# A change to a kernel

A Trainium2 kernel in Tile. Each change is traced through the code before it is run; then its result is given, and at the end why.

## The inputs

From the reference program:

~~~python
D_MODEL = 2048
BATCH = 1
SEQ = 256
DEPTH = 1
CTX_LEN = 256
GRID_W = 64
ATTN_HEADS = 8
ATTN_HEAD_DIM = 64
ATTN_VALUE_DIM = 2 * ATTN_HEAD_DIM
ATTN_WIDTH = ATTN_HEADS * ATTN_VALUE_DIM
QK_WIDTH = 2 * ATTN_HEADS * ATTN_HEAD_DIM
ROPE_THETA = 10000.0
Q_BLOCK = 128
POOL_WINDOWS = (2, 4, 8, 16)
POOL_GROUPS = len(POOL_WINDOWS)
POOL_WIDTH = D_MODEL // 2
POOL_GROUP_DIM = POOL_WIDTH // POOL_GROUPS
N_BRANCHES = 2
D_FF = 4 * D_MODEL
EPS = 1e-6
Q_OFF = 0
K_OFF = Q_OFF + QK_WIDTH
V_OFF = K_OFF + QK_WIDTH
P_OFF = V_OFF + ATTN_WIDTH
G_OFF = P_OFF + POOL_WIDTH
IN_WIDTH = G_OFF + N_BRANCHES * D_MODEL
kernel_name = "hybrid_diffattn_pool_dit_layer"
_drawn_inputs = setup_inputs
def setup_inputs(seed: int = 0) -> dict:
    key = jax.random.key(seed)
    ks = jax.random.split(key, 24)
    f32 = jnp.float32
    def nrm(k, shape, scale):
        return jax.random.normal(k, shape, f32) * scale
    return {
        "x": nrm(ks[0], (BATCH, SEQ, D_MODEL), 1.0),
        "c": nrm(ks[1], (BATCH, D_MODEL), 1.0),
        "ctx": nrm(ks[2], (BATCH, CTX_LEN, D_MODEL), 1.0),
        "c_ctx": nrm(ks[3], (D_MODEL,), 1.0),
        "w_mod": nrm(ks[4], (DEPTH, D_MODEL, 6 * D_MODEL), D_MODEL ** -0.5),
        "b_mod": nrm(ks[5], (DEPTH, 6 * D_MODEL), 0.02),
        "norm_attn_w": 1.0 + nrm(ks[6], (DEPTH, D_MODEL), 0.1),
        "w_in": nrm(ks[7], (DEPTH, D_MODEL, IN_WIDTH), D_MODEL ** -0.5),
        "q_norm_w": 1.0 + nrm(ks[8], (DEPTH, ATTN_HEAD_DIM), 0.1),
        "k_norm_w": 1.0 + nrm(ks[9], (DEPTH, ATTN_HEAD_DIM), 0.1),
        "lambda_q1": nrm(ks[10], (DEPTH, ATTN_HEAD_DIM), 0.1),
        "lambda_k1": nrm(ks[11], (DEPTH, ATTN_HEAD_DIM), 0.1),
        "lambda_q2": nrm(ks[12], (DEPTH, ATTN_HEAD_DIM), 0.1),
        "lambda_k2": nrm(ks[13], (DEPTH, ATTN_HEAD_DIM), 0.1),
        "subln_w": 1.0 + nrm(ks[14], (DEPTH, ATTN_VALUE_DIM), 0.1),
        "pool_w": nrm(ks[15], (DEPTH, POOL_GROUPS, POOL_GROUP_DIM, POOL_GROUP_DIM), POOL_GROUP_DIM ** -0.5),
        "pool_scale": 1.0 + nrm(ks[16], (DEPTH, POOL_WIDTH), 0.1),
        "w_a_up": nrm(ks[17], (DEPTH, ATTN_WIDTH, D_MODEL), ATTN_WIDTH ** -0.5),
        "w_b_up": nrm(ks[18], (DEPTH, POOL_WIDTH, D_MODEL), POOL_WIDTH ** -0.5),
        "w_o": nrm(ks[19], (DEPTH, D_MODEL, D_MODEL), D_MODEL ** -0.5),
        "norm_mlp_w": 1.0 + nrm(ks[20], (DEPTH, D_MODEL), 0.1),
        "w_ff1": nrm(ks[21], (DEPTH, D_MODEL, D_FF), D_MODEL ** -0.5),
        "w_ff2": nrm(ks[22], (DEPTH, D_FF, D_MODEL), D_FF ** -0.5),
    }
def setup_inputs(seed=0):
    import zlib
    import numpy as np
    out = dict(_drawn_inputs(seed))
    spreads = {}
    factors = {'q_norm_w': 4.508,
     'k_norm_w': 3.719,
     'lambda_q1': 200.0,
     'lambda_q2': 158.096,
     'lambda_k2': 8.0}
    for name, (base, spread) in spreads.items():
        noise = np.random.default_rng([zlib.crc32(name.encode()), seed]).standard_normal(out[name].shape)
        drawn = base * np.exp(spread * noise) if base else spread * noise
        out[name] = __import__('jax').numpy.asarray(drawn.astype(out[name].dtype))
    for name, factor in factors.items():
        out[name] = (out[name] * factor).astype(out[name].dtype)
    return out
~~~

## The kernel

This version passes the check below. Lines that stand in the diff are not repeated here, as marked.

~~~python
# ... lines 1 to 5 stand in the diff
from concourse import mybir
from concourse._compat import with_exitstack
F32 = mybir.dt.float32
F32R = mybir.dt.float32r
AF = mybir.ActivationFunctionType
ALU = mybir.AluOpType
AX = mybir.AxisListType
P = 128
D = 2048
KT = D // P
T = 256
NH = 8
EPS = 1e-6
LAM0 = 0.8 - 0.6 * math.exp(0.0)
SQ_MAX = 3.39e38
SUM_MAX = 3.385e38
WINDOWS = (2, 4, 8, 16)
PRM = {}
_o = 0
for _n, _w in (("ident", 128), ("c", 16), ("cc", 16), ("bsa", 16), ("bca", 16), ("nw", 16),
               ("pscale", 8), ("subln", 1), ("edge", 60)):
    PRM[_n] = (_o, _o + _w)
    _o += _w
PRM_W = _o
PRQ = {}
_o = 0
for _n, _w in (("cos", 128), ("sin", 128), ("wq", 64), ("wk", 64), ("lq1", 64), ("lk1", 64),
               ("lq2", 64), ("lk2", 64)):
    PRQ[_n] = (_o, _o + _w)
    _o += _w
PRQ_W = _o
@with_exitstack
def layer(ctx: ExitStack, tc, a, out):
    nc = tc.nc
    pool = ctx.enter_context(tc.tile_pool(name="sb", bufs=1))
    psum = ctx.enter_context(tc.tile_pool(name="ps", bufs=8, space=bass.MemoryType.PSUM))
    act, vec, pe, gp = nc.scalar, nc.vector, nc.tensor, nc.gpsimd
    def bank(name):
        return psum.tile([P, 512], F32, tag="ps", name=name)
    def work(name, shape=None, dt=F32):
        return pool.tile(shape or [P, 512], dt, tag="w2", name=name, bufs=7)
    def s16(name, shape, dt=F32):
        return pool.tile(shape, dt, tag="s16", name=name, bufs=7)
    def s8(name, shape, dt=F32):
        return pool.tile(shape, dt, tag="s8", name=name, bufs=2)
    def small(name, n):
        return pool.tile([P, n], F32, tag="sm", name=name, bufs=12)
    def pairtile(name):
# ... lines 54 to 74 stand in the diff
        vec.tensor_sub(lo, src, hi.bitcast(F32))
    def mm3(o, l_hi, l_lo, r_hi, r_lo, start, stop):
# ... lines 77 to 85 stand in the diff
        vec.scalar_tensor_tensor(t, y, -0.5, y, ALU.mult, ALU.mult)
        vec.tensor_mul(t, t, v)
        vec.scalar_tensor_tensor(y, t, 1.5, y, ALU.add, ALU.mult)
        return y
    prm = pool.tile([P, PRM_W], F32, tag="prm", name="prm")
    prq = s8("prq", [P, PRQ_W])
# ... lines 92 to 100 stand in the diff
        return prm[:, lo:hi]
    def pq(name):
        lo, hi = PRQ[name]
        return prq[:, lo:hi]
    ident = pr("ident")
    ones = pool.tile([P, P], F32, tag="ones", name="ones")
    vec.memset(ones, 1.0)
    ebias = pool.tile([P, 1], F32, tag="ebias", name="ebias")
# ... lines 109 to 115 stand in the diff
    vec.memset(cv.bitcast(F32), 0.0)
    silk = sil.rearrange("p a k -> p k a")
    act.copy(cv[:, :, 0:2], silk)
    vec.tensor_sub(cv[:, :, 2:4], silk, cv[:, :, 0:2].bitcast(F32))
    b1 = small("b1", 16)
    vec.tensor_scalar(b1, pr("bca"), 1.0, None, ALU.add)
    tabs = pool.tile([P, 4, 2, 64], F32, tag="tabs", name="tabs")
    wkt = pool.tile([P, 64], F32, tag="wkt", name="wkt")
    vec.tensor_copy(wkt, pq("wk"))
    for i, w in enumerate(("wq", "wk")):
        wv = pq(w)
        for t in range(2):
            vec.tensor_mul(tabs[:, 2 * i, t, :], pq("cos")[:, t * 64:t * 64 + 64], wv)
            so = tabs[:, 2 * i + 1, t, :].rearrange("p (a b f) -> p a b f", a=2, b=2)
            si = pq("sin")[:, t * 64:t * 64 + 64].rearrange("p (a b f) -> p a b f", a=2, b=2)
            wr = wv.rearrange("p (a b f) -> p a b f", a=2, b=2)
            for b in range(2):
                vec.tensor_mul(so[:, :, b, :], si[:, :, b, :], wr[:, :, 1 - b, :])
    lm = work("lm", [P, 2, 64])
    lam2 = small("lam2", 2)
    for i in range(2):
        vec.tensor_mul(lm[:, i, :], pq(f"lq{i + 1}"), pq(f"lk{i + 1}"))
    vec.reduce_sum(lam2, lm, axis=AX.X)
    act.activation(lam2, lam2, AF.Exp)
    nlam = pool.tile([P, 1], F32, tag="nlam", name="nlam")
    vec.tensor_sub(nlam, lam2[:, 1:2], lam2[:, 0:1])
# ... lines 142 to 180 stand in the diff
        ms = small("ms", 16)
        act.copy(ms, pt[:, 0:16])
        m3 = ms.rearrange("p (i c) -> p i c", c=4)
        col = small("col", 8)
        c3 = col.rearrange("p (i c) -> p i c", c=2)
        vec.tensor_add(c3, m3[:, :, 0:2], m3[:, :, 2:4])
        ks = slice(2 * j, 2 * j + 2)
        vec.tensor_add(c3[:, 0:2, :], c3[:, 0:2, :], b1[:, ks].unsqueeze(2).broadcast_to([P, 2, 2]))
# ... lines 189 to 194 stand in the diff
                                  ALU.mult, ALU.add)
            k8 = (2 * j) % 8
            ht = h[j // 4]
            split(ht[:, 0, k8:k8 + 2, :], ht[:, 1, k8:k8 + 2, :], hw)
    def tokens(nt):
        return [(hL, 0), (hL, 1), (hC, 0), (hC, 1)][:nt]
# ... lines 201 to 216 stand in the diff
        act.activation(sq, ps, AF.Square)
        ss = small("qss", 8)
        vec.reduce_sum(ss, sq.rearrange("p (h d) -> p h d", d=64), axis=AX.X)
        vec.tensor_scalar(ss, ss, 1.0 / 64, EPS, ALU.mult, ALU.add)
        r = rsq(ss, 8)
        r3 = raw.rearrange("p (h d) -> p h d", d=64)
        vec.tensor_mul(r3, r3, r.unsqueeze(2).broadcast_to([P, 8, 64]))
        m1 = work("qm1")
        m3 = m1.rearrange("p (h d) -> p h d", d=64)
        if tt < 2:
            vec.tensor_mul(m3, r3, tabs[:, tab, tt, :].unsqueeze(1).broadcast_to([P, 8, 64]))
            m2 = work("qm2")
            for ax in range(2):
                for b in range(2):
                    o = ax * 32 + b * 16
                    i = ax * 32 + (1 - b) * 16
                    vec.tensor_mul(m2.rearrange("p (h d) -> p h d", d=64)[:, :, o:o + 16], r3[:, :, i:i + 16],
                                   tabs[:, tab + 1, tt, o:o + 16].unsqueeze(1).broadcast_to([P, 8, 16]))
# ... lines 235 to 259 stand in the diff
        for name in ("ga", "cm", "sm", "gm"):
            if name == "ga":
                dst, off = ga_bc, 0
            elif name == "gm":
                mods["gm"] = s8("gm_bc", [P, D])
                dst, off = mods["gm"], 0
            else:
                if "sb" not in mods:
                    mods["sb"] = s16("sb", [P, 2, D])
                dst, off = (mods["sb"][:, 0, :], 0) if name == "cm" else (mods["sb"][:, 1, :], 0)
            for half in range(2):
                acc = pool.tile([P, 1024], F32, tag="macc", name="macc", bufs=2)
                gp.memset(acc, 0.0)
                nc.gpsimd.dma_start(acc[0:1, :], a["b_" + name][half])
                for k in range(KT):
                    raw = raw_chunk(a["w_" + name][half, k])
                    vec.scalar_tensor_tensor(acc, raw, sil[:, 0, k:k + 1], acc, ALU.mult, ALU.add)
                    yield
                for q in range(2):
                    ps = bank("late")
                    pe.matmul(ps, ones, acc[:, q * 512:q * 512 + 512], start=True, stop=True)
                    o = dst[:, half * 1024 + q * 512:half * 1024 + q * 512 + 512]
                    if name == "cm":
                        wr = work("nmw")
                        nc.gpsimd.dma_start(wr, a["nmw"][2 * half + q])
                        vec.scalar_tensor_tensor(o, ps, 1.0, wr, ALU.add, ALU.mult)
                    else:
                        act.copy(o, ps)
    late[0] = late_gen()
# ... lines 289 to 307 stand in the diff
    def scores(h, qt):
        pp, mx, sm = [], small("mx", 2), small("sm2", 2)
        bs = []
        for p in range(2):
            ps = bank("sc")
            sl = slice(64 * p, 64 * p + 64)
            pe.matmul(ps, qT[sl, h, qt * P:qt * P + P], kT[sl, h, :], start=True, stop=True)
            vec.reduce_max(mx[:, p:p + 1], ps, axis=AX.X)
            bs.append(ps)
        vec.tensor_scalar(mx, mx, -0.125, None, ALU.mult)
        for p in range(2):
            e = work("e")
            act.activation(e, bs[p], AF.Exp, bias=mx[:, p:p + 1], scale=0.125, accum_out=sm[:, p:p + 1])
            pp.append(e)
        r = small("rs", 2)
        vec.reciprocal(r, sm)
        vec.tensor_mul(r[:, 1:2], r[:, 1:2], nlam)
        vec.tensor_scalar(pp[1], pp[1], r[:, 1:2], None, ALU.mult)
        vec.scalar_tensor_tensor(pp[0], pp[0], r[:, 0:1], pp[1], ALU.mult, ALU.add)
        return pp[0]
    def a_transpose(h, qt, at):
        if qt == 0:
            aTs[h] = pool.tile([P, 4, T], F32, tag="aT", name="aT", bufs=2)
        pt = bank("aTp")
        for i in range(4):
            pe.transpose(pt[:, i * P:i * P + P], at[:, i * P:i * P + P], ident)
        act.copy(aTs[h][:, :, qt * P:qt * P + P], pt.rearrange("p (i t) -> p i t", t=P))
    def av(h):
        if h % 2 == 0:
            ob[h // 2] = bank("ob")
        ps = ob[h // 2]
        for kc in range(4):
            pe.matmul(ps[:, (h % 2) * T:(h % 2) * T + T], v[:, kc, h * P:h * P + P], aTs[h][:, kc, :],
                      start=(kc == 0), stop=(kc == 3))
        if h % 2 == 1:
            osb = work("osb")
            act.copy(osb, ps)
# ... lines 345 to 360 stand in the diff
        for u in units + [None]:
            cur = scores(*u) if u else None
            if prev is not None:
                (h, qt), at = prev
                a_transpose(h, qt, at)
# ... lines 366 to 390 stand in the diff
            s0 = 8 - w // 2
            n1 = w // 2 - 1
            e0 = PRM["edge"][0] + sum(x - 1 for x in WINDOWS[:g]) * 2
            for i in range(2):
                src, oth = work("za", [P, T + 16]), work("zb", [P, T + 16])
                gp.memset(src[:, 0:8], 0.0)
                gp.memset(src[:, T + 8:T + 16], 0.0)
                gp.tensor_copy(src[:, 8:T + 8], u[:, i, :])
                step, n = 1, T + 16
                while step < w:
                    n -= step
                    gp.tensor_add(oth[:, 0:n], src[:, 0:n], src[:, step:step + n])
                    src, oth = oth, src
                    step *= 2
                vec.tensor_mul(src[:, s0:s0 + w // 2], src[:, s0:s0 + w // 2], prm[:, e0:e0 + w // 2])
                if n1:
                    vec.tensor_mul(src[:, s0 + T - n1:s0 + T], src[:, s0 + T - n1:s0 + T],
                                   prm[:, e0 + w // 2:e0 + w // 2 + n1])
                vec.scalar_tensor_tensor(d[:, i * T:i * T + T], src[:, s0:s0 + T], 1.0 / w, u[:, i, :],
                                         ALU.mult, ALU.subtract)
# ... lines 411 to 505 stand in the diff
            vec.scalar_tensor_tensor(yt[:, t, fs], yt[:, t, fs], r2[:, t:t + 1], mods["sb"][:, 1, fs], ALU.mult, ALU.add)
            for kk in range(2):
                pe.transpose(pt[:, kk * T + t * P:kk * T + t * P + P],
                             yt[:, t, kp * T + kk * P:kp * T + kk * P + P], ident)
        k8 = (2 * kp) % 8
        ht = h2[kp // 4]
        split(ht[:, 0, k8:k8 + 2, :], ht[:, 1, k8:k8 + 2, :], pt.rearrange("p (a t) -> p a t", t=T))
    acc = s16("acc", [P, 2, D])
    acts = {}
# ... lines 515 to 521 stand in the diff
                mm3(o, hi[:, sl], lo[:, sl], act_slice(h2, k, 0), act_slice(h2, k, 1),
                    k == 0 and f % 2 == 0, k == KT - 1 and f % 2 == 1)
        at = pairtile("act")
        acts[b] = at
        for i in range(4):
            r = work("relu")
            act.activation(r, bs[i], AF.Relu)
            sq = work("rsq2")
            gp.tensor_mul(sq, r, r)
            split(at[:, 0, 2 * i:2 * i + 2, :], at[:, 1, 2 * i:2 * i + 2, :], sq.rearrange("p (a t) -> p a t", t=T))
    def ff2(b):
# ... lines 533 to 539 stand in the diff
                if b == 0:
                    act.copy(acc[:, t, gs], bs[t])
                elif b < 7:
                    vec.tensor_add(acc[:, t, gs], bs[t], acc[:, t, gs])
                else:
                    o = work("o")
                    vec.tensor_mul(o, bs[t], mods["gm"][:, gs])
                    vec.tensor_add(o, o, acc[:, t, gs])
                    nc.sync.dma_start(out[t * P:t * P + P, gs], o)
    ff1(0)
    for b in range(8):
        if b < 7:
            ff1(b + 1)
        else:
            for g in range(4):
                gs = slice(g * 512, g * 512 + 512)
                for t in range(2):
                    gp.tensor_mul(acc[:, t, gs], acc[:, t, gs], mods["gm"][:, gs])
                    gp.tensor_add(acc[:, t, gs], acc[:, t, gs], x1[:, t, gs])
        ff2(b)
def _xs(w):
    k, n = w.shape
    return w.reshape(k // 256, 2, P, n // 512, 512).transpose(3, 0, 2, 1, 4).reshape(n // 512, k // 256, P, 1024)
def _ws(w):
    k, n = w.shape
    return w.reshape(k // 1024, 8, P, n // P, P).transpose(3, 0, 2, 1, 4).reshape(n // P, k // 1024, P, 1024)
def _ko(w):
    k, n = w.shape
    return w.reshape(k // P, P, n // 1024, 1024).transpose(2, 0, 1, 3)
def _cols(v):
    return v.reshape(-1, P).T
def _layout(inp):
    f = {k: np.asarray(v) for k, v in inp.items()}
    m = {}
    def put(name, arr):
# ... lines 575 to 581 stand in the diff
        put("w_" + n, wm[:, chunk[n]].reshape(4, 4, P, 8, 256).transpose(3, 0, 2, 1, 4).reshape(8, 4, P, 1024))
    for n in ("ga", "cm", "sm", "gm"):
        put("w_" + n, _ko(wm[:, chunk[n]]))
        put("b_" + n, bm[chunk[n]].reshape(2, 1, 1024))
    put("nmw", np.broadcast_to(f["norm_mlp_w"][0].reshape(4, 1, 512), (4, P, 512)))
    wi = f["w_in"][0]
    put("w_q", _xs(wi[:, 0:1024]))
    put("w_k", _xs(wi[:, 1024:2048]))
    put("w_v", _xs(wi[:, 2048:3072]))
# ... lines 591 to 597 stand in the diff
    put("w_ff1", _ko(f["w_ff1"][0]))
    w2 = f["w_ff2"][0].reshape(8, 1024, D)
    put("w_ff2", np.stack([_xs(w2[b]) for b in range(8)]))
    edge = []
    t = np.arange(T)
    for w in WINDOWS:
        cnt = np.clip(t + w // 2, 0, T) - np.clip(t - w // 2, 0, T)
        e = np.float32(w) / cnt.astype(np.float32)
        ee = np.concatenate([e[:w // 2], e[T - (w // 2 - 1):] if w > 2 else e[:0]])
        edge.append(np.concatenate([ee, np.zeros(2 * (w - 1) - len(ee), np.float32)]))
    edge = np.concatenate(edge)
    pc = {"ident": np.eye(P, dtype=np.float32), "c": _cols(f["c"][0]), "cc": _cols(f["c_ctx"]),
          "bsa": _cols(bm[chunk["sa"]]), "bca": _cols(bm[chunk["ca"]]), "nw": _cols(f["norm_attn_w"][0]),
          "pscale": _cols(f["pool_scale"][0]), "subln": f["subln_w"][0][:, None],
          "edge": np.broadcast_to(edge, (P, len(edge)))}
    prm = np.zeros((P, PRM_W), np.float32)
    for n, v in pc.items():
        lo = PRM[n][0]
        prm[:, lo:lo + v.shape[1]] = v
    m["prm"] = prm
    inv = (np.float32(10000.0) ** (-np.arange(0, 32, 2, dtype=np.float32) / np.float32(32))).astype(np.float32)
    row = (t // 64).astype(np.float32)[:, None] * inv[None]
    col = (t % 64).astype(np.float32)[:, None] * inv[None]
    cos = np.concatenate([np.cos(row), np.cos(row), np.cos(col), np.cos(col)], 1)
    sin = np.concatenate([-np.sin(row), np.sin(row), -np.sin(col), np.sin(col)], 1)
    pc = {"cos": cos.reshape(2, P, 64).transpose(1, 0, 2).reshape(P, 128),
          "sin": sin.reshape(2, P, 64).transpose(1, 0, 2).reshape(P, 128),
          "wq": f["q_norm_w"], "wk": f["k_norm_w"], "lq1": f["lambda_q1"], "lk1": f["lambda_k1"],
          "lq2": f["lambda_q2"], "lk2": f["lambda_k2"]}
    prq = np.zeros((P, PRQ_W), np.float32)
    for n, v in pc.items():
        lo, hi = PRQ[n]
        prq[:, lo:hi] = np.broadcast_to(v, (P, hi - lo))
    m["prq"] = prq
    return m
def kernel(**inputs):
    import concourse.bacc as bacc
    from concourse.bass_utils import run_bass_kernel_spmd
    arrays = _layout(inputs)
    nc = bacc.Bacc("TRN2", target_bir_lowering=False, num_devices=1)
    aps = {n: nc.dram_tensor(f"in_{n}_dram", v.shape, mybir.dt.from_np(v.dtype), kind="ExternalInput").ap()
           for n, v in arrays.items()}
    out = nc.dram_tensor("out_0_dram", (T, D), F32, kind="ExternalOutput").ap()
    with tile.TileContext(nc) as tc:
        layer(tc, aps, out)
    r = run_bass_kernel_spmd(nc, [{f"in_{n}_dram": v for n, v in arrays.items()}], core_ids=[0])
    return r.results[0]["out_0_dram"].reshape(1, T, D)
~~~

## The check

Each version is built for the chip and then run in the instruction-level simulator with its race detector on. The run must end, and the outputs must be finite and agree with the reference within bounds. A version can fail by a data race, a semaphore race, a deadlock, NaN or inf, wrong values, a read of memory that it has not written, or a refusal by the build. The simulator fills memory that was never written with NaN and refuses most reads of bytes that still belong to an earlier tile. Tile gives a tile its slot at its first write; tiles of one tag take their slots in the order in which the code first writes them, while other ready work may be reordered; a deadlock over slots is found when the kernel is built.

## Change 1, to the kernel above

~~~diff
--- before.py
+++ after.py
@@ -1,5 +1,5 @@
 import math
-from contextlib import ExitStack
+from contextlib import ExitStack, nullcontext
 import numpy as np
 import concourse.bass as bass
 import concourse.tile as tile
@@ -54,21 +54,109 @@
         return s16(name, [P, 2, 8, T], F32R)
     late = [None]
     credit = [0.0]
-    def raw_chunk(src):
-        raw = pool.tile([P, 1024], F32, tag="raw", name="raw", bufs=5)
+    waiting = []
+    def later(n, fn):
+        waiting.append([n, fn])
+    def tick():
+        for w in waiting:
+            w[0] -= 1
+        while waiting:
+            due = [w for w in waiting if w[0] <= 0]
+            if not due:
+                break
+            waiting.remove(due[0])
+            due[0][1]()
+    def flush():
+        while waiting:
+            waiting.pop(0)[1]()
+    def raw_chunk(src, n=1024):
+        raw = pool.tile([P, n], F32, tag="raw", name="raw", bufs=5)
         nc.sync.dma_start(raw, src)
         return raw
-    def wchunk(src, rate=0.0):
-        raw = raw_chunk(src)
-        hi = pool.tile([P, 1024], F32R, tag="whi", name="whi", bufs=3)
-        lo = pool.tile([P, 1024], F32R, tag="wlo", name="wlo", bufs=3)
+    stream = []
+    def plan(name, *idx, rate=0.0):
+        stream.append(((name,) + idx, rate))
+    for m in range(9):
+        for i in range(8 if m < 8 else 0):
+            plan("w_ca" if i < 4 else "w_sa", m, i % 4)
+            if i == 0 and m > 1:
+                plan("w_q", 0, m - 2)
+            if i == 2 and m > 0:
+                plan("w_k", 0, m - 1)
+        if m == 0:
+            for i in range(4):
+                plan("cT", i)
+    for n, ch in (("w_q", 6), ("w_k", 7), ("w_q", 7)):
+        plan(n, 0, ch)
+    for n, g, rate in (("w_v", 0, 0.5), ("w_q", 1, 0.75), ("w_k", 1, 0.75), ("w_v", 1, 0.25)):
+        for ch in range(8):
+            plan(n, g, ch, rate=rate)
+    for g in range(4):
+        for i in range(4):
+            plan("w_p", 2 * g + i // 2, i % 2, rate=0.25)
+        if g > 0:
+            plan("pool_w", g - 1)
+    for fp in range(8):
+        for n in ("w_ga_in", "w_gb_in"):
+            for i in range(4):
+                plan(n, 2 * fp + i // 2, i % 2, rate=0.6)
+            if fp == 0 and n == "w_ga_in":
+                plan("pool_w", 3)
+        for n in ("w_b", "w_a"):
+            for i in range(2):
+                plan(n, 2 * fp + i, 0, rate=0.6)
+    for g in range(4):
+        for ch in range(8):
+            plan("w_o", g, ch, rate=0.6)
+            if g == 0:
+                plan("x", ch // 4, ch % 4)
+    for b in range(9):
+        for k in range(KT if b < 8 else 0):
+            plan("w_ff1", b, k, rate=0.25)
+        for g in range(4 if b > 0 else 0):
+            for ch in range(4):
+                plan("w_ff2", b - 1, g, ch, rate=0.25)
+    AHEAD = 2
+    x1s = []
+    def x1_tile():
+        if not x1s:
+            x1s.append(s16("x1", [P, 2, D]))
+        return x1s[0]
+    loaded = []
+    done = [0]
+    def load_next():
+        key, rate = stream[len(loaded)]
+        src = a[key[0]]
+        for i in key[1:]:
+            src = src[i]
+        if key[0] in ("cT", "x"):
+            dst = cT[:, 4 * key[1]:4 * key[1] + 4, :] if key[0] == "cT" else x1_tile()[:, key[1], key[2] * 512:key[2] * 512 + 512]
+            nc.sync.dma_start(dst, src)
+            loaded.append((key, None, None))
+            return
+        n = src.shape[-1]
+        raw = raw_chunk(src, n)
+        hi = pool.tile([P, n], F32R, tag="whi", name="whi", bufs=3)
+        lo = pool.tile([P, n], F32R, tag="wlo", name="wlo", bufs=3)
         act.copy(hi, raw)
         vec.tensor_sub(lo, raw, hi.bitcast(F32))
+        loaded.append((key, hi, lo))
         credit[0] += rate
         while credit[0] >= 1.0:
             credit[0] -= 1.0
             if late[0] is not None:
                 next(late[0], None)
+    def wchunk(*key):
+        while len(loaded) < min(done[0] + 1 + AHEAD, len(stream)) or loaded[done[0]][1] is None:
+            if loaded and done[0] < len(loaded) and loaded[done[0]][1] is None:
+                done[0] += 1
+                continue
+            load_next()
+        got, hi, lo = loaded[done[0]]
+        assert got == key, (got, key)
+        loaded[done[0]] = None
+        done[0] += 1
+        tick()
         return hi, lo
     def split(hi, lo, src):
         act.copy(hi, src)
@@ -77,9 +165,9 @@
         pe.matmul(o, l_hi, r_hi, start=start, stop=False)
         pe.matmul(o, l_hi, r_lo, start=False, stop=False)
         pe.matmul(o, l_lo, r_hi, start=False, stop=stop)
-    def rsq(v, n):
+    def rsq(v, n, tag=None):
         mk = (lambda nm: small(nm, n)) if n <= 16 else (lambda nm: work(nm, [P, n]))
-        y = mk("rq_y")
+        y = pool.tile([P, n], F32, tag=tag, name=tag, bufs=2) if tag else mk("rq_y")
         act.activation(y, v, AF.Ln, scale=2.0 ** -64)
         act.activation(y, y, AF.Exp, scale=-0.5, bias=ebias)
         t = mk("rq_t")
@@ -92,9 +180,8 @@
     nc.sync.dma_start(prm, a["prm"])
     xT = s16("xT", [P, KT, T])
     cT = s16("cT", [P, KT, T])
-    for dst, src in ((xT, a["xT"]), (cT, a["cT"])):
-        for i in range(4):
-            nc.sync.dma_start(dst[:, 4 * i:4 * i + 4, :], src[i])
+    for i in range(4):
+        nc.sync.dma_start(xT[:, 4 * i:4 * i + 4, :], a["xT"][i])
     nc.scalar.dma_start(prq, a["prq"])
     def pr(name):
         lo, hi = PRM[name]
@@ -109,7 +196,7 @@
     vec.memset(ebias, -32.0 * math.log(2.0))
     sg = small("sg", 32)
     act.activation(sg, prm[:, PRM["c"][0]:PRM["cc"][1]], AF.Sigmoid)
-    ls = nc.scalar.preload_act_table_set("natural_log_exp_and_others")
+    tc.keep_in_program_order(act.preload_act_table_set("natural_log_exp_and_others"))
     sil = pool.tile([P, 2, KT], F32, tag="sil", name="sil")
     vec.tensor_mul(sil.rearrange("p a k -> p (a k)"), sg, prm[:, PRM["c"][0]:PRM["cc"][1]])
     cv = s8("cv", [P, KT, P], F32R)
@@ -142,39 +229,25 @@
     vec.tensor_scalar(nlam, nlam, -LAM0, None, ALU.add)
     sub8 = pool.tile([P, 1], F32, tag="sub8", name="sub8")
     vec.tensor_scalar(sub8, pr("subln"), 1.0 - LAM0, None, ALU.mult)
-    for src in (xT, cT):
-        sb = bank("ssq")
-        for i in range(8):
-            sq = work("sq")
-            act.activation(sq, src[:, 2 * i:2 * i + 2, :].rearrange("p a t -> p (a t)"), AF.Square)
-            pe.matmul(sb, ones, sq, start=(i == 0), stop=(i == 7))
-        v = work("v", [P, T])
-        act.copy(v, sb[:, 0:T])
-        vec.tensor_add(v, v, sb[:, T:2 * T])
-        vec.tensor_scalar(v, v, 1.0 / D, EPS, ALU.mult, ALU.add)
-        r = rsq(v, T)
-        for i in range(8):
-            vec.tensor_mul(src[:, 2 * i:2 * i + 2, :], src[:, 2 * i:2 * i + 2, :],
-                           r.unsqueeze(1).broadcast_to([P, 2, T]))
     hL = [pairtile(f"hL{i}") for i in range(2)]
     hC = [pairtile(f"hC{i}") for i in range(2)]
     def act_slice(tiles, k, part):
         return tiles[k // 8][:, part, k % 8, :]
     def tok(tiles, k, part, t):
         return tiles[k // 8][:, part, k % 8, t * P:t * P + P]
-    def mod_step(j):
-        ps = bank("mod")
-        for s, w in enumerate(("w_ca", "w_sa")):
-            for ch in range(4):
-                hi, lo = wchunk(a[w][j, ch])
-                for kk in range(4):
-                    k = 4 * ch + kk
-                    sl = slice(kk * 256, kk * 256 + 256)
-                    o = ps[:, s * 256:s * 256 + 256]
-                    pe.matmul(o, cv[:, k, :], hi[:, sl], start=(k == 0), stop=False)
-                    pe.matmul(o, cv[:, k, :], lo[:, sl], start=False, stop=(k == 15))
+    def mod_chunk(m, i, ps):
+        hi, lo = wchunk("w_ca" if i < 4 else "w_sa", m, i % 4)
+        o = ps[:, i // 4 * 256:i // 4 * 256 + 256]
+        for kk in range(4):
+            k = 4 * (i % 4) + kk
+            sl = slice(kk * 256, kk * 256 + 256)
+            pe.matmul(o, cv[:, k, :], hi[:, sl], start=(k == 0), stop=False)
+            pe.matmul(o, cv[:, k, :], lo[:, sl], start=False, stop=(k == 15))
+    def mod_rows(ps):
         rows = work("rows", [4, 512])
         act.copy(rows, ps[0:4, :])
+        return rows
+    def mod_columns(j, rows, rC):
         pt = bank("modT")
         for i in range(4):
             pe.transpose(pt[:, 4 * i:4 * i + 4], rows[:, i * P:i * P + P], ident[0:4, 0:4])
@@ -189,6 +262,8 @@
         vec.tensor_mul(c3[:, 0:2, :], c3[:, 0:2, :], pr("nw")[:, ks].unsqueeze(2).broadcast_to([P, 2, 2]))
         vec.tensor_add(c3[:, 2:4, :], c3[:, 2:4, :], pr("bsa")[:, ks].unsqueeze(2).broadcast_to([P, 2, 2]))
         for t, (src, h) in enumerate(((xT, hL), (cT, hC))):
+            if t == 1:
+                normalize(cT, rC, j)
             hw = work("hw", [P, 2, T])
             for kk in range(2):
                 vec.tensor_scalar(hw[:, kk, :], src[:, 2 * j + kk, :], c3[:, kk, t:t + 1], c3[:, 2 + kk, t:t + 1],
@@ -201,16 +276,16 @@
     def xmm(banks, toks, k, hi, lo, sl, first, last):
         for ps, (h, t) in zip(banks, toks):
             mm3(ps, tok(h, k, 0, t), tok(h, k, 1, t), hi[:, sl], lo[:, sl], first, last)
-    def xstat(w, banks, toks, nk=8, rate=0.0):
+    def xstat(w, banks, toks, nk=8):
         for ch in range(nk):
-            hi, lo = wchunk(w[ch], rate)
+            hi, lo = wchunk(*w, ch)
             for kk in range(2):
                 k = 2 * ch + kk
                 xmm(banks, toks, k, hi, lo, slice(kk * 512, kk * 512 + 512), k == 0, k == 2 * nk - 1)
-            yield
+            yield len(banks)
     qT = s8("qT", [P, NH, T])
     kT = s16("kT", [P, NH, 2 * T])
-    def qk_evac(ps, tt, g, dest, tab):
+    def qk_evac(ps, tt, g, dest, tab, wait):
         raw = work("qraw")
         act.copy(raw, ps)
         sq = work("qsq")
@@ -235,25 +310,72 @@
             gp.tensor_add(m1, m1, m2)
         else:
             vec.tensor_mul(m3, r3, wkt.unsqueeze(1).broadcast_to([P, 8, 64]))
-        pt = bank("qkT")
-        for i in range(4):
-            pe.transpose(pt[:, i * P:i * P + P], m1[:, i * P:i * P + P], ident)
-        act.copy(dest[:, 4 * g:4 * g + 4, tt * P:tt * P + P], pt.rearrange("p (i t) -> p i t", t=P))
-    kb = [bank(f"k0_{t}") for t in range(4)]
-    qb = [bank(f"q0_{t}") for t in range(2)]
-    mod_step(0)
-    for j in range(8):
-        if j < 7:
-            mod_step(j + 1)
-        for w, bs in ((a["w_k"][0], kb), (a["w_q"][0], qb)):
-            hi, lo = wchunk(w[j])
-            for kk in range(2):
-                k = 2 * j + kk
-                xmm(bs, tokens(len(bs)), k, hi, lo, slice(kk * 512, kk * 512 + 512), k == 0, k == KT - 1)
+        def turn():
+            pt = bank("qkT")
+            for i in range(4):
+                pe.transpose(pt[:, i * P:i * P + P], m1[:, i * P:i * P + P], ident)
+            act.copy(dest[:, 4 * g:4 * g + 4, tt * P:tt * P + P], pt.rearrange("p (i t) -> p i t", t=P))
+        later(wait, turn)
+    def norm_rows(src):
+        sb = bank("ssq")
+        for i in range(8):
+            sq = work("sq")
+            act.activation(sq, src[:, 2 * i:2 * i + 2, :].rearrange("p a t -> p (a t)"), AF.Square)
+            pe.matmul(sb, ones, sq, start=(i == 0), stop=(i == 7))
+        v = work("v", [P, T])
+        act.copy(v, sb[:, 0:T])
+        vec.tensor_add(v, v, sb[:, T:2 * T])
+        vec.tensor_scalar(v, v, 1.0 / D, EPS, ALU.mult, ALU.add)
+        return rsq(v, T, "aT")
+    def normalize(src, r, i):
+        vec.tensor_mul(src[:, 2 * i:2 * i + 2, :], src[:, 2 * i:2 * i + 2, :], r.unsqueeze(1).broadcast_to([P, 2, T]))
+    rL = norm_rows(xT)
+    for i in range(8):
+        normalize(xT, rL, i)
+    ps = bank("mod")
+    for i in range(8):
+        mod_chunk(0, i, ps)
+    rows = mod_rows(ps)
+    rC = norm_rows(cT)
+    def first_group(w, bs, j):
+        hi, lo = wchunk(w, 0, j)
+        for kk in range(2):
+            k = 2 * j + kk
+            for t, at in enumerate(tokens(len(bs))):
+                xmm([bs[t]], [at], k, hi, lo, slice(kk * 512, kk * 512 + 512), k == 0, k == KT - 1)
+                yield
+    def steps(g, n):
+        for _ in range(n):
+            next(g)
+    kb, qb = [], []
+    for m in range(1, 8):
+        ps = bank("mod")
+        for i in range(8):
+            mod_chunk(m, i, ps)
+            if i == 0:
+                if m == 2:
+                    qb = [bank(f"q0_{t}") for t in range(2)]
+                if m > 1:
+                    gq = first_group("w_q", qb, m - 2)
+                    steps(gq, 2)
+                mod_columns(m - 1, rows, rC)
+            elif i == 1:
+                if m > 1:
+                    steps(gq, 2)
+            else:
+                if i == 2:
+                    kb = kb or [bank(f"k0_{t}") for t in range(4)]
+                    gk = first_group("w_k", kb, m - 1)
+                steps(gk, 1 if i < 6 else 2)
+        rows = mod_rows(ps)
+    mod_columns(7, rows, rC)
+    steps(first_group("w_q", qb, 6), 4)
+    steps(first_group("w_k", kb, 7), 8)
+    steps(first_group("w_q", qb, 7), 4)
     for t in range(4):
-        qk_evac(kb[t], t, 0, kT, 2)
+        qk_evac(kb[t], t, 0, kT, 2, 2 + t)
     for t in range(2):
-        qk_evac(qb[t], t, 0, qT, 0)
+        qk_evac(qb[t], t, 0, qT, 0, 6 + t)
     ga_bc = s8("ga_bc", [P, D])
     mods = {}
     def late_gen():
@@ -289,19 +411,20 @@
     v = s16("v", [P, 4, 1024])
     def v_group(g):
         bs = [bank(f"v{g}_{t}") for t in range(4)]
-        yield from xstat(a["w_v"][g], bs, tokens(4), rate=1.0)
+        yield from xstat(("w_v", g), bs, tokens(4))
         for t in range(4):
             act.copy(v[:, t, g * 512:g * 512 + 512], bs[t])
     def k_group(g):
         bs = [bank(f"k{g}_{t}") for t in range(4)]
-        yield from xstat(a["w_k"][g], bs, tokens(4), rate=1.0)
+        yield from xstat(("w_k", g), bs, tokens(4))
         for t in range(4):
-            qk_evac(bs[t], t, g, kT, 2)
+            qk_evac(bs[t], t, g, kT, 2, 3 + 2 * t)
     def q_group(g):
         bs = [bank(f"q{g}_{t}") for t in range(2)]
-        yield from xstat(a["w_q"][g], bs, tokens(2), rate=0.5)
+        for _ in xstat(("w_q", g), bs, tokens(2)):
+            yield 0
         for t in range(2):
-            qk_evac(bs[t], t, g, qT, 0)
+            qk_evac(bs[t], t, g, qT, 0, 2 + t)
     oT = pairtile("oT")
     aTs = {}
     ob = {}
@@ -345,16 +468,18 @@
             sq = work("osq")
             act.activation(sq, ps, AF.Square)
             vec.tensor_scalar(sq, sq, SQ_MAX, None, ALU.min)
-            sp = bank("osum")
-            pe.matmul(sp, ones, sq, start=True, stop=True)
-            vv = work("ov")
-            vec.tensor_scalar(vv, sp, SUM_MAX, 1.0 / P, ALU.min, ALU.mult)
-            vec.tensor_scalar(vv, vv, EPS, None, ALU.add)
-            r = rsq(vv, 512)
-            vec.scalar_tensor_tensor(r, sp, SUM_MAX, r, ALU.is_lt, ALU.mult)
-            vec.scalar_tensor_tensor(osb, osb, sub8, r, ALU.mult, ALU.mult)
-            o2 = osb.rearrange("p (a t) -> p a t", t=T)
-            split(oT[:, 0, h - 1:h + 1, :], oT[:, 1, h - 1:h + 1, :], o2)
+            def norm():
+                sp = bank("osum")
+                pe.matmul(sp, ones, sq, start=True, stop=True)
+                vv = work("ov")
+                vec.tensor_scalar(vv, sp, SUM_MAX, 1.0 / P, ALU.min, ALU.mult)
+                vec.tensor_scalar(vv, vv, EPS, None, ALU.add)
+                r = rsq(vv, 512)
+                vec.scalar_tensor_tensor(r, sp, SUM_MAX, r, ALU.is_lt, ALU.mult)
+                vec.scalar_tensor_tensor(osb, osb, sub8, r, ALU.mult, ALU.mult)
+                o2 = osb.rearrange("p (a t) -> p a t", t=T)
+                split(oT[:, 0, h - 1:h + 1, :], oT[:, 1, h - 1:h + 1, :], o2)
+            later(4, norm)
     def attention(h0, h1):
         units = [(h, qt) for h in range(h0, h1) for qt in range(2)]
         prev = None
@@ -366,25 +491,27 @@
                 if qt == 1 and h > h0:
                     av(h - 1)
             if u is None:
+                yield
                 av(h1 - 1)
             prev = (u, cur)
             yield
     ybh = [None]
+    diff = []
     def pooling():
         yb = pairtile("yb")
         ybh[0] = yb
-        pw = [None, None]
+        diff.clear()
         for g, w in enumerate(WINDOWS):
             ps = bank("pin")
             for i in range(2):
                 for kc in range(2):
-                    hi, lo = wchunk(a["w_p"][2 * g + i, kc], 0.5)
+                    hi, lo = wchunk("w_p", 2 * g + i, kc)
                     for kk in range(8):
                         k = 8 * kc + kk
                         sl = slice(kk * P, kk * P + P)
                         mm3(ps[:, i * T:i * T + T], hi[:, sl], lo[:, sl], act_slice(hL, k, 0), act_slice(hL, k, 1),
                             k == 0, k == KT - 1)
-                    yield
+                    yield 2
             u = work("u", [P, 2, T])
             act.copy(u, ps.rearrange("p (a t) -> p a t", t=T))
             d = work("d")
@@ -411,95 +538,98 @@
             dh = work("dh", [P, 512], F32R)
             dl = work("dl", [P, 512], F32R)
             split(dh, dl, d)
-            if g % 2 == 0:
-                pw[0], pw[1] = wchunk(a["pool_w"][g // 2], 0.5)
-            pd = bank("pd")
-            for i in range(2):
-                for k in range(2):
-                    sl = slice((g % 2) * 512 + k * T + i * P, (g % 2) * 512 + k * T + i * P + P)
-                    mm3(pd[:, i * T:i * T + T], pw[0][:, sl], pw[1][:, sl], dh[:, k * T:k * T + T],
-                        dl[:, k * T:k * T + T], k == 0, k == 1)
-            y = work("py", [P, 2, T])
-            for i in range(2):
-                act.activation(y[:, i, :], pd[:, i * T:i * T + T], AF.Copy, scale=pr("pscale")[:, 2 * g + i:2 * g + i + 1])
-            split(yb[:, 0, 2 * g:2 * g + 2, :], yb[:, 1, 2 * g:2 * g + 2, :], y)
+            if g > 0:
+                pool_out(g - 1, *diff[g - 1])
+            diff.append((dh, dl))
+    def pool_out(g, dh, dl):
+        wh, wl = wchunk("pool_w", g)
+        pd = bank("pd")
+        for i in range(2):
+            for k in range(2):
+                sl = slice(k * T + i * P, k * T + i * P + P)
+                mm3(pd[:, i * T:i * T + T], wh[:, sl], wl[:, sl], dh[:, k * T:k * T + T],
+                    dl[:, k * T:k * T + T], k == 0, k == 1)
+        y = work("py", [P, 2, T])
+        for i in range(2):
+            act.activation(y[:, i, :], pd[:, i * T:i * T + T], AF.Copy, scale=pr("pscale")[:, 2 * g + i:2 * g + i + 1])
+        split(ybh[0][:, 0, 2 * g:2 * g + 2, :], ybh[0][:, 1, 2 * g:2 * g + 2, :], y)
     mix = []
-    def wstat(ps, w, f, nkc, tiles, rate):
+    def wstat(ps, w, f, nkc, tiles):
         for i in range(2):
             for kc in range(nkc):
-                hi, lo = wchunk(w[f + i, kc], rate)
+                hi, lo = wchunk(w, f + i, kc)
                 for kk in range(8):
                     k = 8 * kc + kk
                     sl = slice(kk * P, kk * P + P)
                     mm3(ps[:, i * T:i * T + T], hi[:, sl], lo[:, sl], act_slice(tiles, k, 0), act_slice(tiles, k, 1),
                         k == 0, k == 8 * nkc - 1)
-                yield
+                yield 2
     def gates():
         for fp in range(8):
             if fp % 4 == 0:
                 mix.append(pairtile(f"mix{fp // 4}"))
             part = []
-            for gname, wname in (("w_ga_in", "w_a"), ("w_gb_in", "w_b")):
+            for gname in ("w_ga_in", "w_gb_in"):
                 pg = bank("pg")
-                yield from wstat(pg, a[gname], 2 * fp, 2, hL, 0.5)
+                yield from wstat(pg, gname, 2 * fp, 2, hL)
                 sgm = work("sgm")
                 act.activation(sgm, pg, AF.Sigmoid)
+                part.append(sgm)
+                if fp == 0 and gname == "w_ga_in":
+                    pool_out(3, *diff[3])
+            for i, wname in ((1, "w_b"), (0, "w_a")):
                 py = bank("pyy")
-                yield from wstat(py, a[wname], 2 * fp, 1, [oT] if wname == "w_a" else [ybh[0]], 0.5)
-                vec.tensor_mul(sgm, sgm, py)
-                part.append(sgm)
+                yield from wstat(py, wname, 2 * fp, 1, [oT] if wname == "w_a" else [ybh[0]])
+                vec.tensor_mul(part[i], part[i], py)
             vec.tensor_add(part[0], part[0], part[1])
             k8 = (2 * fp) % 8
             m = mix[fp // 4]
             split(m[:, 0, k8:k8 + 2, :], m[:, 1, k8:k8 + 2, :], part[0].rearrange("p (a t) -> p a t", t=T))
-    def run(bulk, side=None, every=1):
-        n = 0
-        for _ in bulk:
-            n += 1
-            if side is not None and n % every == 0:
+    def run(bulk, side, every):
+        n = -every
+        for w in bulk:
+            n += w
+            while n >= every:
+                n -= every
                 next(side, None)
-        if side is not None:
-            for _ in side:
-                pass
     def chain(*gens):
         for g in gens:
             yield from g
-    run(v_group(0))
-    run(chain(k_group(1), q_group(1), v_group(1)), attention(0, 4), 3)
-    run(pooling(), attention(4, 8), 1)
-    run(gates())
-    act_ln = nc.scalar.preload_act_table_set("natural_log_exp_and_others")
-    x1 = s16("x1", [P, 2, D])
-    for t in range(2):
-        nc.gpsimd.dma_start(x1[:, t, :], a["x"][t])
+    run(v_group(0), iter(()), 1)
+    run(chain(q_group(1), k_group(1), v_group(1), pooling(), gates()), attention(0, 8), 6)
+    flush()
+    tc.keep_in_program_order(act.preload_act_table_set("natural_log_exp_and_others"))
+    x1 = x1_tile()
     ssq = small("ssq8", 8)
     yt = s16("yt", [P, 2, D])
     for g in range(4):
         bs = [bank(f"wo{t}") for t in range(2)]
         for ch in range(8):
-            hi, lo = wchunk(a["w_o"][g, ch], 0.5)
+            hi, lo = wchunk("w_o", g, ch)
             for kk in range(2):
                 k = 2 * ch + kk
                 xmm(bs, [(mix, 0), (mix, 1)], k, hi, lo, slice(kk * 512, kk * 512 + 512), k == 0, k == KT - 1)
         gs = slice(g * 512, g * 512 + 512)
+        if g == 3:
+            while "gm" not in mods:
+                next(late[0])
+        with (tc.high_priority(2000) if g == 3 else nullcontext()):
+            tmp = [work("xtmp") for t in range(2)]
+            for t in range(2):
+                vec.tensor_mul(tmp[t], bs[t], ga_bc[:, gs])
+            for t in range(2):
+                vec.tensor_add(x1[:, t, gs], tmp[t], x1[:, t, gs])
+                sq = work("x1sq")
+                act.activation(sq, x1[:, t, gs], AF.Square, accum_out=ssq[:, 4 * t + g:4 * t + g + 1])
+            if g == 3:
+                rv = small("rv", 2)
+                vec.reduce_sum(rv, ssq.rearrange("p (t g) -> p t g", g=4), axis=AX.X)
+                vec.tensor_scalar(rv, rv, 1.0 / D, EPS, ALU.mult, ALU.add)
+                r2 = rsq(rv, 2)
         for t in range(2):
-            tmp = work("xtmp")
-            vec.tensor_mul(tmp, bs[t], ga_bc[:, gs])
-            vec.tensor_add(x1[:, t, gs], tmp, x1[:, t, gs])
-            sq = work("x1sq")
-            act.activation(sq, x1[:, t, gs], AF.Square, accum_out=ssq[:, 4 * t + g:4 * t + g + 1])
-    while "gm" not in mods:
-        next(late[0])
-    for g in range(4):
-        gs = slice(g * 512, g * 512 + 512)
-        for t in range(2):
-            gp.tensor_mul(yt[:, t, gs], x1[:, t, gs], mods["sb"][:, 0, gs])
-    rv = small("rv", 2)
-    vec.reduce_sum(rv, ssq.rearrange("p (t g) -> p t g", g=4), axis=AX.X)
-    vec.tensor_scalar(rv, rv, 1.0 / D, EPS, ALU.mult, ALU.add)
-    r2 = rsq(rv, 2)
+            vec.tensor_mul(yt[:, t, gs], x1[:, t, gs], mods["sb"][:, 0, gs])
     h2 = [pairtile(f"h2_{i}") for i in range(2)]
-    for kp in range(8):
+    def hidden2(kp):
         fs = slice(kp * T, kp * T + T)
         pt = bank("h2T")
         for t in range(2):
@@ -515,7 +645,11 @@
     def ff1(b):
         bs = [bank(f"f1_{i}") for i in range(4)]
         for k in range(KT):
-            hi, lo = wchunk(a["w_ff1"][b, k], 0.5)
+            if b == 0 and k % 2 == 0:
+                for kp in ((0, 1) if k == 0 else (k // 2 + 1,)):
+                    if kp < 8:
+                        hidden2(kp)
+            hi, lo = wchunk("w_ff1", b, k)
             for f in range(8):
                 sl = slice(f * P, f * P + P)
                 o = bs[f // 2][:, (f % 2) * T:(f % 2) * T + T]
@@ -533,7 +667,7 @@
         at = [acts[b]]
         for g in range(4):
             bs = [bank(f"f2_{t}") for t in range(2)]
-            for _ in xstat(a["w_ff2"][b, g], bs, [(at, 0), (at, 1)], nk=4, rate=0.5):
+            for _ in xstat(("w_ff2", b, g), bs, [(at, 0), (at, 1)], nk=4):
                 pass
             gs = slice(g * 512, g * 512 + 512)
             for t in range(2):
@@ -575,7 +709,7 @@
         m[name] = np.ascontiguousarray(arr)
     for n, s in (("xT", "x"), ("cT", "ctx")):
         put(n, f[s][0].T.reshape(4, 4, P, T).transpose(0, 2, 1, 3))
-    put("x", f["x"][0].reshape(2, P, D))
+    put("x", f["x"][0].reshape(2, P, 4, 512).transpose(0, 2, 1, 3))
     wm, bm = f["w_mod"][0], f["b_mod"][0]
     chunk = {n: slice(i * D, (i + 1) * D) for i, n in enumerate(("sa", "ca", "ga", "sm", "cm", "gm"))}
     for n in ("ca", "sa"):
@@ -591,7 +725,7 @@
     put("w_p", _ws(wi[:, 3072:4096]))
     put("w_ga_in", _ws(wi[:, 4096:6144]))
     put("w_gb_in", _ws(wi[:, 6144:8192]))
-    put("pool_w", f["pool_w"][0].reshape(2, 2, 2, P, T).transpose(0, 3, 1, 2, 4).reshape(2, P, 1024))
+    put("pool_w", f["pool_w"][0].reshape(4, 2, P, T).transpose(0, 2, 1, 3).reshape(4, P, 512))
     put("w_a", _ws(f["w_a_up"][0]))
     put("w_b", _ws(f["w_b_up"][0]))
     put("w_o", _xs(f["w_o"][0]))
~~~

### Trace

1. Hunks in order.
- Imports gain `nullcontext`.
- `later`/`tick`/`flush` hold a queue of deferred closures. `plan`/`stream`/`load_next`/`wchunk(*key)` load weights two chunks ahead (tags `raw` 5, `whi`/`wlo` 3) and also load `cT` and `x1`.
- `rsq` can take a tag; `rL` and `rC` use tag `aT`.
- The mod phase becomes `mod_chunk`/`mod_rows`/`mod_columns`, interleaved with `first_group`.
- `qk_evac` defers `turn`.
- The end of `av` for odd heads defers `norm`, which writes `oT`, by `later(4, norm)`.
- One `run(chain(q,k,v,pooling,gates), attention(0, 8), 6)` replaces separate runs; the drain loop at the end of `run` is gone.
- `pool_out` is split off and runs one group late; `pool_w` becomes four 512-wide chunks.
- The gates order becomes ga, gb, w_b, w_a.
- `x1` arrives by sync DMA in `[2,4,P,512]` pieces. The w_o tail, `yt` and `hidden2` are reordered.

2. Plan against use, first phase. For m=0 the use is eight mod chunks, and the plan adds `cT` after them. For m=2 the plan gives ca0, w_q 0, ca1, ca2, w_k 1, ca3 and so on. The code calls `mod_chunk(2,0)`, then `steps(gq,2)` which fetches w_q 0, then at i==2 fetches w_k m-1=1. For m=8 the plan gives w_q 6 and w_k 7, followed by w_q 7. The plan block for m=8 has no inner trips, so its tail loop supplies `("w_q", 6), ("w_k", 7), ("w_q", 7)`. The three final `steps` match.

3. First-group counts. w_k yields 2*4=8 per chunk; `steps` gives 1 each for i=2..5 and 2 each for i=6,7, which is 8. w_q yields 4; the steps are 2+2. No matmul is left unissued.

4. `cT` readiness. `norm_rows(cT)` follows mod 0. While mod 0's last chunk (index 7) is fetched, `len(loaded)` must reach 10, so entries 8 and 9 (`cT` 0 and 1) are loaded. Are `cT` 2 and 3 written before the Square reads them? The `while` ends once `len(loaded)` is 10 and `loaded[7][1]` is not None. Pieces 2 and 3 are therefore not issued at that point.

5. Correction to step 4: the indices must be counted from the plan itself. For m=0, `i == 0 and m > 1` and `i == 2 and m > 0` are both false, so the mod chunks are indices 0..7 and `cT` occupies 8..11. In `wchunk` for index 7, `done[0]`=7 and the target is `min(7+1+2, ...)`=10. The loop loads entry 9, entry 8 being loaded already, and stops: `10 < 10` is false and `loaded[7][1]` is a real tile. Only `cT[:, 0:8, :]` has been requested.

6. Does anything load the rest before the read? After the `mod_chunk(0, i, ps)` loop come `rows = mod_rows(ps)` and `rC = norm_rows(cT)`. `mod_rows` makes no fetch. `norm_rows` runs `for i in range(8)` with `src[:, 2 * i:2 * i + 2, :]`, so i=4..7 read `cT[:, 8:16, :]`. The removed startup loop was the one that loaded `cT` in full. The next `wchunk` is `mod_chunk(1, 0, ps)`, after `norm_rows`. Its call loads entries 10 and 11 only then. Tile orders conflicting accesses by program order, so the Square of i=4 has no producer. The later DMA becomes a write after that read, which cannot repair it. This is a read of memory never written, on every schedule. The slot is a fresh `s16` slot, so those bytes hold NaN.

7. Could `loaded[...][1] is None` force more loads? That clause applies only when the entry at `done[0]` is a non-weight. At call 7 it is a weight. The finding stands.

8. Attention against gates. In `run`, the k-th `next` comes at total weight 6+6k. q yields 0, k gives 8*4=32, v gives 32 and pooling gives 16*2=32, so 96 precede gates. `attention(0, 8)` has 16 unit yields, the new yield, and a last one, so `av(7)` runs at the 18th `next`, at weight 114. That is the ninth gates yield: 4 for ga, 4 for gb, and the first w_b.

9. From there, when does `norm` for heads 6,7 fire? `later(4, norm)` counts `wchunk` calls: second w_b (3 left), first w_a (2), second w_a (1), first ga of fp=1 (0). Both fp=0 w_a chunks run `act_slice(tiles, k, 0)` for k=0..7 on `[oT]`, which includes `oT[:, :, 6:8, :]`. The only writer, `split(oT[:, 0, h - 1:h + 1, :], ...)` with h=7, is issued afterwards. This is a second read before write, also independent of schedule, met much later than `cT`.

10. PSUM in the first phase: `kb` 4, `qb` 2, `mod` 1 and `modT` 1 make 8 banks, equal to `bufs=8`. `ssq` for `cT` comes before `kb`. The deferred `turn` closures run during v_group(0) and need one bank beside four v banks. No deadlock follows from these counts.

11. Tag `w2`, pooling g=3: the 15th `next` falls at its last yield. Held are one `e`, `osb` and its `sq`, and `dh`/`dl` of g=2, which is five; `u`, `za` and `zb` would make eight against seven. `pool_out(2)` matmuls depend on none of those new tiles and can be scheduled earlier, freeing `dh`/`dl`. This closes on reordering of ready work, less firmly than a straight count.

12. Tag `aT`: `rL` and `rC` die before `aTs[0]`. In the loop, heads h-1 and h are live, which is two of two. At the end, `av(6)` precedes the new yield and `av(7)` follows it.

13. `x1` and pool weights. `x` pieces index `[t, q]` with `[P,512]`, matching `x1[:, t, q*512:...]`. `pool_w` slices reach 256+128+128=512 of width 512. The stream places pool_w 0..2 after w_p of g=1..3, and pool_w 3 after the fp=0 ga chunks, matching the calls.

14. Weighing. Two reads have their writer behind them in the program: `cT` pieces 2 and 3 in `norm_rows(cT)`, and `oT` heads 6 and 7 in the first w_a chunks. The `cT` one comes first, is certain on every schedule, and touches bytes no instruction has written. The forecast is that the run stops on that unwritten read. A build-time slot deadlock in pooling is the lesser alternative, and NaN is how the same fault might otherwise be reported.

Verdict before the run: it reads memory that it has not written, or goes out of bounds (chance of passing: 4 in 100).

### Result

The version read memory that it had not written, or went out of bounds.

~~~text
RuntimeError: Attempt to read data for sbuf tensor cT_65 (id: 9) accessed memory that's uninitialized
~~~

## Trying a fix

Steps 5 and 6 found it: `cT_65` is `cT`, whose last two pieces follow its Squares. Planning them earlier cures it. Step 9's late `norm` needs `flush()` before `w_a`. Likewise `3 + 2 * t` delays the last `kT` turn to the ninth chunk; `scores(4, 0)` runs after the seventh.

~~~diff
--- before.py
+++ after.py
@@ -84,7 +84,6 @@
             if i == 2 and m > 0:
                 plan("w_k", 0, m - 1)
-        if m == 0:
-            for i in range(4):
-                plan("cT", i)
+            if m == 0 and i > 3:
+                plan("cT", i - 4)
     for n, ch in (("w_q", 6), ("w_k", 7), ("w_q", 7)):
         plan(n, 0, ch)
@@ -419,5 +418,5 @@
         yield from xstat(("w_k", g), bs, tokens(4))
         for t in range(4):
-            qk_evac(bs[t], t, g, kT, 2, 3 + 2 * t)
+            qk_evac(bs[t], t, g, kT, 2, 2 + t)
     def q_group(g):
         bs = [bank(f"q{g}_{t}") for t in range(2)]
@@ -579,4 +578,6 @@
                     pool_out(3, *diff[3])
             for i, wname in ((1, "w_b"), (0, "w_a")):
+                if wname == "w_a":
+                    flush()
                 py = bank("pyy")
                 yield from wstat(py, wname, 2 * fp, 1, [oT] if wname == "w_a" else [ybh[0]])
~~~

The last mod 0 chunk becomes entry 10, so entries up to 12 load, and `cT` 3 is entry 11. The `kT` turns end at the fifth chunk, before `scores(4, 0)`. The flushed `norm` holds at most seven `w2` tiles, counting both gate tiles, `osb` and `sq`: equal to seven slots. The remaining risk is a slot deadlock where deferred transposes or `pool_out(2)` must be reordered ahead; ready work makes passing likelier. Chance of passing: 77 in 100.

The patched version passed the check.

The run confirms that the `cT` read is gone and that the build finds no slot deadlock; the patched version was not run on a chip. The patch cures the fault: piece 3 is entry 11 and the last mod 0 fetch loads through entry 12. The `flush()` and `2 + t` hunks were not tested alone. They shorten deferrals: heads 6 and 7 wait one chunk where `later(4, norm)` asked for four.

## Why change 1 failed

The rule is from code and message: a tile's writer must be issued before its reader, and look-ahead depth alone does not ensure it. Before the change, the startup loop over `(xT, a["xT"]), (cT, a["cT"])` loaded all of `cT` ahead of its Squares.

The same rule covers two reads that the failing run did not reach. `scores(4, 0)` reads all of `kT[sl, 4, :]`. It is the ninth `next`, at weight 6 + 6*9 = 60 = 32 + 28, after seven w_v chunks. With `3 + 2 * t` the turn for t = 3 waits for nine chunk fetches. Before the change `qk_evac` transposed at once, and `attention(4, 8)` ran after `k_group(1)`. Likewise `norm` ran inside `av`, and the drain at the end of `run` finished attention before `run(gates())`, so `oT` was whole.

A chip would be harmed: by the code, the sum of squares behind `rC` would take in whatever bytes SBUF held. Not run there.

The trace in hindsight. Steps 5 and 6 decided it.

Step 2 has false words: "For m=8 the plan gives w_q 6 and w_k 7". The inner loop has no trips at m=8; the list after it plans them, as the same step then says.

The second fault of steps 8 and 9 recounts correctly: `av(7)` comes at weight 6 + 18*6 = 114, and four ticks end after both w_a chunks of fp=0. It did not show in a run of its own. The patched version empties the queue before w_a.

Step 14 says "Two reads have their writer behind them in the program". There is a third, which no step counted: the last `kT` turn of `k_group(1)` comes two chunks after `scores(4, 0)`.

Step 11 closed on an argument about reordering. Reaching the simulator shows that the build found no slot deadlock.

To carry over. When up-front loads move into a shared prefetch stream, count the entries issued by the last fetch before each read of a preloaded tile, and see that they include every piece that the read covers. Count each deferred write in the same way against its first reader.
